# A change to a kernel

A Trainium2 kernel in raw Bass. Each change is traced through the code before it is run; then its result is given, and at the end why.

## The inputs

From the reference program:

~~~python
D_MODEL = 2048
BATCH = 1
SEQ = 256
DEPTH = 2
CHUNK = 64
QBLOCK = 128
N_A_LAYERS = DEPTH // 2
N_B_LAYERS = DEPTH - N_A_LAYERS
EXPAND = 2
W_A = EXPAND * D_MODEL
POOL_WINDOWS = (2, 4, 8, 16)
N_POOL_GROUPS = len(POOL_WINDOWS)
G_A = W_A // N_POOL_GROUPS
N_HEADS = 16
QK_NOPE = 128
QK_ROPE = 64
QK_HEAD = QK_NOPE + QK_ROPE
V_HEAD = 128
KV_LORA = 512
Q_LORA = 512
W_B = N_HEADS * V_HEAD
ROPE_THETA = 10000.0
EPS = 1e-6
DEPTH_2 = 1
HEAD_DIM = 64
A_HEADS = 16
A_KV_HEADS = 2
WINDOW = 128
BLOCK = 128
B_HEADS = 16
KV_RANK = 256
IDX_HEADS = 16
IDX_DIM = 64
TOPK_MAX = 256
NUM_BUCKETS = 32
MAX_DISTANCE = 128
D_FF = 5632
CONV_WIDTH = 3
NEG_INF = -1e30
IDX_SCALE = IDX_DIM ** -0.5 * IDX_HEADS ** -0.5
MIX_WIDTH = (A_HEADS + B_HEADS) * HEAD_DIM
A_Q = A_HEADS * HEAD_DIM
A_KV = A_KV_HEADS * HEAD_DIM
B_Q = B_HEADS * HEAD_DIM
I_Q = IDX_HEADS * IDX_DIM
IN_WIDTH = A_Q + 2 * A_KV + B_Q + KV_RANK + I_Q + IDX_DIM + IDX_HEADS
_drawn_inputs = setup_inputs
def setup_inputs(seed=0):
    out = dict(first_inputs(seed))
    for name, value in second_inputs(seed + 1).items():
        if name != "x":
            out[name + "_2"] = value
    return out
def setup_inputs(seed=0):
    import zlib
    import numpy as np
    out = dict(_drawn_inputs(seed))
    spreads = {}
    factors = {'a_norm_g': 3.294,
     'a_scale': 4.562,
     'kv_norm_g': 8.0,
     'kv_latent_g': 8.0,
     'k_norm_g': 8.0,
     'b_norm_g': 8.0,
     'b_q_latent_g': 8.0,
     'b_q_norm_g': 8.0,
     'norm_attn_2': 17.196,
     'attn_sinks_2': 64.0,
     'kv_norm_2': 64.0,
     'norm_ffn_2': 33.792,
     'conv_b_2': 62.104,
     'norm_final_2': 7.812,
     'b_mod_2': 3.54,
     'rel_bias_2': 8.0}
    for name, (base, spread) in spreads.items():
        noise = np.random.default_rng([zlib.crc32(name.encode()), seed]).standard_normal(out[name].shape)
        drawn = base * np.exp(spread * noise) if base else spread * noise
        out[name] = __import__('jax').numpy.asarray(drawn.astype(out[name].dtype))
    for name, factor in factors.items():
        out[name] = (out[name] * factor).astype(out[name].dtype)
    return out
~~~

## The kernel

This version passes the check below. Parts that the changes do not touch are left out, as marked.

~~~python
from contextlib import ExitStack
import numpy as np
import concourse.bass as bass
from concourse import mybir
F32 = mybir.dt.float32
F32R = mybir.dt.float32r
I32 = mybir.dt.int32
ALU = mybir.AluOpType
ACT = mybir.ActivationFunctionType
AX = mybir.AxisListType
P = 128
TOK = 256
HALVES = TOK // P
D = 2048
KD = D // P
# ... lines 16 to 22 left out
HEADS = 16
# ... lines 24 to 27 left out
HD = 64
TILES = HEADS * HD // P
# ... lines 30 to 34 left out
DFF = 5632
KF = DFF // P
FBLOCKS = DFF // 512
IDX_SCALE = HD ** -0.5 * HEADS ** -0.5
COL_QA, COL_KA, COL_VA, COL_QB, COL_C, COL_QI, COL_KW = 0, 1024, 1152, 1280, 2304, 2560, 3584
# ... lines 40 to 46 stand in the diff
SLAB_N = 512
SLAB = SLAB_K * SLAB_N
SC = P + TOK
V_A_NORM, V_A_SCALE, V_KV_NORM, V_KV_LAT, V_B_NORM, V_Q_LAT = 0, 16, 48, 64, 68, 84
V_NORM_ATTN, V_C, V_KV_NORM2, V_KN, V_QN, V_KR, V_QR, V_KRS, V_QRS = 88, 104, 120, 122, 123, 124, 125, 126, 127
V_BMOD, V_NORM_FFN, V_NORM_FIN, V_CONV, V_CONVB = 128, 224, 240, 256, 256 + 3 * KF
V_ROWS = V_CONVB + KF
# ... lines 54 to 88 left out
    cols, at = {}, 0
# ... lines 90 to 94 left out
LOW, MOD_AT, W_AT, MID, H_AT, FAR = 16512, 73824, 82048, 114816, 148288, 181056
MOD_RING = 3
MOD_RAW_AT = SB_END - MOD_RING * 4096
GROUP_AT = [0] + [40 + 56 * g for g in range(GROUPS)]
GATE_AT = [16, 72, 128, 168]
GATED_AT = [40, 96, 152, 192]
# ... lines 101 to 109 stand in the diff
        due = max(due, x + min(y - x, (n - a) * (y - x) // (b - a))) if n >= a else due
    return due
def pair_at(n):
    return PAIRS_AT + 8 * n
def is_query(k):
    return PAIRS_AT <= k < OUT_AT and (k - PAIRS_AT) % 8 in (2, 3)
def ff_at(i):
    return FF_AT + (16 + 24 * (i - 1) if i else 0)
class Count:
# ... lines 119 to 124 left out
    def total(self):
        return self.k
    def slot(self, ring):
        return self.k % ring
    def turn(self, ring, add=0):
        return self.k // ring + add
def two_block_kernel(nc, t, out, cols):
    fixed = ExitStack()
    with fixed:
        def home(start, end):
            at = [start]
            def sb(name, shape, dt=F32):
                tile = nc.alloc_sbuf_tensor_at(name, shape, dt, offset=at[0])
                at[0] += -(-4 * int(np.prod(shape[1:])) // 32) * 32
                assert at[0] <= end, (name, at[0], end)
                return tile
            return sb
        def sem(name):
            return fixed.enter_context(nc.semaphore(name))
# ... lines 144 to 146 left out
        tmp = [low(f"tmp{s}", [P, 4, TOK]) for s in range(2)]
        table = low("table", [P, cols["mask_rows"][0]])
        vec = low("vec", [P, V_ROWS])
        ones = low("ones", [P, TOK])
# ... lines 151 to 156 left out
        silu_c = low("silu_c", [P, KD])
# ... lines 158 to 165 left out
        x_inv = low("x_inv", [P, HALVES])
        warm = low("warm", [P, 1])
# ... lines 168 to 172 left out
        h_hi = h_sb("h_hi", [P, KD, TOK], F32R)
        h_lo = h_sb("h_lo", [P, KD, TOK], F32R)
# ... lines 175 to 179 left out
        acc = [fixed.enter_context(nc.psum_tensor(f"acc{s}", [P, 4, TOK], F32)) for s in range(2)]
        sums = fixed.enter_context(nc.psum_tensor("sums", [P, 2, 512], F32))
        side = fixed.enter_context(nc.psum_tensor("side", [P, 2, 512], F32))
# ... lines 183 to 190 left out
        rows = [mid(f"vec_rows{s}", [P, P]) for s in range(4)]
# ... lines 192 to 227 left out
        far = home(FAR + 16384, MOD_RAW_AT - 1024)
# ... lines 229 to 231 left out
        q_lo = far("q_lo", [P, 4, TOK], F32R)
        m_kinv = far("m_kinv", [P, 2 * TOK])
        mid = home(MID, H_AT)
# ... lines 235 to 241 stand in the diff
        ki_dup = sin
        ka_dup = far("ka_dup", [P, 2, TOK])
        va_tok = rms_inv[:, :].rearrange("p (h d) -> p h d", h=HALVES)
        wi_tok = far("wi_tok", [P, HALVES, HEADS])
        probT = [far(f"probT{s}", [P, 2, SC]) for s in range(2)]
        idx, idx_work = probT[0][:, 0, :], probT[1][:, 0, :]
        top8 = far("top8", [P, HALVES, 8])
        quota = far("quota", [P, HALVES])
# ... lines 250 to 261 left out
        y_tok = [mid(f"y_tok{m}", [P, HALVES, 512]) for m in range(4)]
# ... lines 263 to 265 left out
        raw_landed = [sem(f"raw_landed{s}") for s in range(RING)]
        hi_ready = sem("hi_ready")
        lo_ready = sem("lo_ready")
        slab_used = sem("slab_used")
        acc_taken = [sem(f"acc_taken{s}") for s in range(2)]
        ident_in, table_in, vec_in, rel_in, pos_in, bias_in, bias_out, sinks_in = map(sem, (
# ... lines 272 to 278 stand in the diff
        x_ready = sem("x_ready")
        x_squared, x_meaned, x_diag, x_spread = map(sem, ("x_squared", "x_meaned", "x_diag", "x_spread"))
        sq_added = sem("sq_added")
        sq_ready, sq_summed, std_ready, norm_ready, h_hi_ready, h_lo_ready = map(sem, (
            "sq_ready", "sq_summed", "std_ready", "norm_ready", "h_hi_ready", "h_lo_ready"))
        pool_ready, pool_hi_ready, pool_lo_ready = map(sem, ("pool_ready", "pool_hi_ready", "pool_lo_ready"))
        y_hi_ready, y_lo_ready = map(sem, ("y_hi_ready", "y_lo_ready"))
        csilu_ready, mod_summed, mod_ready = map(sem, ("csilu_ready", "mod_summed", "mod_ready"))
        mod_landed = [sem(f"mod_landed{s}") for s in range(MOD_RING)]
        lat_sq, lat_stat, lat_std, lat_norm, lat_hi_ready, lat_lo_ready = map(sem, (
            "lat_sq", "lat_stat", "lat_std", "lat_norm", "lat_hi_ready", "lat_lo_ready"))
        angle_ready, trig_ready, kr_ready, kr_done = map(sem, ("angle_ready", "trig_ready", "kr_ready", "kr_done"))
        m_ksq, m_sq, m_swapped, m_folded, gate_in, gate_ready, m_stat, m_std, m_recip, m_diag_ready, m_spread, m_kinv_ready, m_qk, m_score, m_max_ready, m_exp, m_prob_ready, \
            m_turned, m_turned_in, m_pv, m_out_ready, m_mix_hi, mix_lo = map(sem, (
                "m_ksq", "m_sq", "m_swapped", "m_folded", "gate_in", "gate_ready", "m_stat", "m_std", "m_recip", "m_diag_ready", "m_spread", "m_kinv_ready", "m_qk", "m_score", "m_max_ready",
                "m_exp", "m_prob_ready", "m_turned", "m_turned_in", "m_pv", "m_out_ready", "m_mix_hi", "mix_lo"))
        side_done, side_taken = map(sem, ("side_done", "side_taken"))
        idx_dots, idx_relu, idx_added = map(sem, ("idx_dots", "idx_relu", "idx_added"))
        att = []
        for kind in ("win", "sel"):
            att.append({n: sem(f"{kind}_{n}") for n in (
                "score", "max", "exp", "inv", "prob", "turned", "turned_in", "pv", "mix_hi", "mix_lo")})
        conv_silu_ready, f_hi_ready, f_lo_ready = map(sem, ("conv_silu_ready", "f_hi_ready", "f_lo_ready"))
        fin_ready, fin_turned, fin_inv = map(sem, ("fin_ready", "fin_turned", "fin_inv"))
        y_copied = sem("y_copied")
        y_scaled = [sem(f"y_scaled{m}") for m in range(4)]
        y_stored = sem("y_stored")
        dve_step = sem("dve_step")
        mod_used = sem("mod_used")
# ... lines 308 to 319 left out
        def _(sp):
            slabs, mod_loads = Count(), Count()
            def load_mod():
                while mod_loads.total() < MOD_RING or mod_loads.total() < min(6 * MOD_TILES, MOD_RING + mod_due(slabs.total() - RING - 1)):
                    n = mod_loads.total()
                    v, j, slot = n // MOD_TILES, n % MOD_TILES, n % MOD_RING
                    if n >= MOD_RING:
                        sp.wait_ge(mod_used, n + 1 - MOD_RING)
                    sp.dma_start(mod_raw[slot][:, :], t["w_mod_2"][0][(j // 2) * P:(j // 2 + 1) * P, bass.ds(v * D + (j % 2) * 1024, 1024)])\
                        .then_inc(mod_landed[slot], 16)
                    mod_loads.step()
            def load(src, k, n):
                sp.wait_ge(lo_ready, slabs.value(1))
# ... lines 333 to 337 left out
            def load_heads(src):
                sp.wait_ge(lo_ready, slabs.value(1))
# ... lines 340 to 360 left out
            def bias_load(kind, h):
                if h == 0:
# ... lines 363 to 365 left out
                    else:
                        sp.wait_ge(att[0]["max"], TILES)
# ... lines 368 to 384 left out
            def late_vectors():
                taps = t["conv_w_2"][0].rearrange("w (r c) -> (w r) c", c=P)
                sp.dma_start(rows[1][0:96, :], t["b_mod_2"][0].rearrange("(r c) -> r c", c=P)).then_inc(vec_in, 16)
                sp.dma_start(rows[1][96:112, :], t["norm_ffn_2"][0].rearrange("(r c) -> r c", c=P)).then_inc(vec_in, 16)
                sp.dma_start(rows[1][112:128, :], t["norm_final_2"].rearrange("(r c) -> r c", c=P)).then_inc(vec_in, 16)
                sp.dma_start(rows[2][:, :], taps[0:P, :]).then_inc(vec_in, 16)
                sp.dma_start(rows[3][0:3 * KF - P, :], taps[P:3 * KF, :]).then_inc(vec_in, 16)
                sp.dma_start(rows[3][3 * KF - P:4 * KF - P, :], t["conv_b_2"][0].rearrange("(r c) -> r c", c=P)).then_inc(vec_in, 16)
# ... lines 393 to 456 left out
            for i in range(FBLOCKS // 2):
                for a in range(2):
                    ff_up(i * 2 + (a + 1))
# ... lines 460 to 466 stand in the diff
        @block.gpsimd
        def _(gp):
            for row, swapped, g in ((V_KR, V_KRS, t["k_norm_g"]), (V_QR, V_QRS, t["b_q_norm_g"][0])):
                for rep in range(2):
                    gp.dma_start(rows[0][row:row + 1, rep * ROPE:(rep + 1) * ROPE], g[NOPE:QK].unsqueeze(0)).then_inc(rope_rows_in, 16)
                    for half in range(2):
                        lo = rep * ROPE + half * (ROPE // 2)
                        frm = NOPE + (1 - half) * (ROPE // 2)
                        gp.dma_start(rows[0][swapped:swapped + 1, lo:lo + ROPE // 2],
                                     g[frm:frm + ROPE // 2].unsqueeze(0)).then_inc(rope_rows_in, 16)
# ... lines 477 to 485 left out
            def scale(kind):
# ... lines 487 to 496 left out
        def _(act):
            slabs, done, macros, groups, lats = (Count() for _ in range(5))
            def split(n):
                for _ in range(n):
                    s = slabs.slot(RING)
                    act.wait_ge(raw_landed[s], slabs.turn(RING, 1) * 16)
                    act.wait_ge(slab_used, slabs.value(1))
# ... lines 504 to 510 left out
            def product(n):
                done.step(n)
                act.wait_ge(slab_used, done.value(RING))
                s = macros.slot(2)
                return s
            def taken(ins):
                ins.then_inc(acc_taken[macros.slot(2)], 1)
                macros.step()
            vec_src = [
                (0, V_A_NORM, 16, t["a_norm_g"][0]), (0, V_A_SCALE, 32, t["a_scale"][0]), (0, V_KV_NORM, 16, t["kv_norm_g"]),
# ... lines 521 to 528 stand in the diff
            def square(m, o):
                act.activation(o[:, :, :], xT[:, 4 * m:4 * m + 4, :], ACT.Square).then_inc(sq_ready, 1)
            def square_added(m):
                by = macros.total() - 4 + m
                act.wait_ge(acc_taken[by % 2], by // 2 + 2)
                if m >= 2:
                    act.wait_ge(sq_added, sq_adds.value(m - 1))
                square(m, tmp[min(m, 1)])
            def root():
                groups.step()
                act.wait_ge(sq_summed, groups.value())
                act.activation(rms_std[:, :], rms_sum, ACT.Sqrt, bias=eps[:, :], scale=1.0 / D).then_inc(std_ready, 1)
# ... lines 541 to 557 left out
            for m in range(4):
                act.wait_ge(x_in[m], 16)
                for half in range(HALVES):
                    o = flat(tmp[half][:, :, :]) if m < 2 else mod_acc[:, half * 1024:(half + 1) * 1024]
                    last = act.activation(o[:, m % 2 * 512:(m % 2 + 1) * 512], x_tok[:, half, m * 512:(m + 1) * 512],
                                          ACT.Square, accum_out=x_sq[:, half, m:m + 1])
                last.then_inc(x_squared, 1)
            split(1)
# ... lines 566 to 577 stand in the diff
            def pooled_hi(q):
                pools.step()
                act.wait_ge(pool_ready, pools.value())
                act.activation(pool_hi[:, 4 * q:4 * q + 4, :], tmp[q][:, :, :], ACT.Copy).then_inc(pool_hi_ready, 1)
            def gate_silu(q):
                s = product(8)
                taken(act.activation(gate_a[:, 4 * q:4 * q + 4, :], acc[s][:, :, :], ACT.Silu))
            def y_split(g, q):
                done.step(4)
                act.wait_ge(acc_taken[macros.slot(2)], macros.turn(2, 2))
                macros.step()
                hi = y_two[g == 2][0]
                act.activation(hi[:, 4 * q:4 * q + 4, :], tmp[q][:, :, :], ACT.Copy).then_inc(y_hi_ready, 1)
# ... lines 591 to 627 left out
            def after_taken():
                act.wait_ge(acc_taken[macros.slot(2)], macros.turn(2, 2))
# ... lines 630 to 634 left out
            def latent_root(k):
                act.wait_ge(lat_stat, lats.value())
                act.activation(rms_std[:, :], lat_sum, ACT.Sqrt, bias=eps[:, :], scale=1.0 / (k * P)).then_inc(lat_std, 1)
            def latent_hi(a, hi, k):
                act.wait_ge(lat_norm, lats.value())
                act.activation(hi[:, :, :], a[:, 0:k, :], ACT.Copy).then_inc(lat_hi_ready, 1)
# ... lines 641 to 674 left out
            def m_stage_k(slot):
# ... lines 676 to 679 left out
                act.activation(tmp[0][:, 0:2, :], acc[s][:, 0:2, :], ACT.Square).then_inc(m_ksq, 1)
            def m_stage_q():
# ... lines 682 to 684 left out
                act.activation(qr_sq[:, :], acc[s][:, 2, :], ACT.Square).then_inc(m_sq, 1)
                return s
            def m_swap(s):
                act.wait_ge(m_qk, pairs.value(1))
                swap_halves(qr_swap, (acc[s][0:ROPE, 2, :], acc[s][ROPE:P, 2, :])).then_inc(m_swapped, 1)
                pairs.step()
            def m_roots():
                act.wait_ge(m_stat, pairs.value())
                act.activation(m_root[:, :], m_squares, ACT.Sqrt, bias=eps[:, :], scale=1.0 / QK).then_inc(m_std, 1)
# ... lines 694 to 698 left out
            def m_turn_in():
                act.wait_ge(m_turned, heads.value())
                act.activation(m_probT[:, :, :], sums[:, :, 0:SC], ACT.Copy).then_inc(m_turned_in, 1)
            def m_spread_in():
                act.wait_ge(m_spread, pairs.value())
                act.activation(m_kinv[:, :], sums[:, 1, :], ACT.Copy, scale=QK ** -0.5).then_inc(m_kinv_ready, 1)
            def m_silu(p):
                act.wait_ge(gate_in, p + 2)
                act.activation(gate_b[:, 2 * p:2 * p + 4, :], gate_b[:, 2 * p:2 * p + 4, :], ACT.Silu).then_inc(gate_ready, 1)
            def m_hi(p, n=1):
                act.wait_ge(m_out_ready, p + n)
                c = slice(2 * p, 2 * (p + n))
                act.activation(h_hi[:, c, :], gate_b[:, c, :], ACT.Copy).then_inc(m_mix_hi, 1)
# ... lines 712 to 750 left out
            split_to(OUT_AT + 9)
            m_exps()
            split_to(OUT_AT + 11)
            m_turn_in()
            split_to(OUT_AT + 14)
            m_hi(PAIRS - 1)
            done.step(32)
# ... lines 758 to 765 stand in the diff
            def take_proj(m):
                s = product(8)
                taken(act.activation(proj[:, 4 * m:4 * m + 4, :], acc[s][:, :, :], ACT.Copy))
            def attention_step(kind, q, at):
                sm = att[kind]
                if 0 <= q - 2:
# ... lines 772 to 774 left out
                    act.activation(o, sums[:, 0, 0:TOK], ACT.Copy).then_inc(sm["mix_hi"], 1)
                split_to(at + 4)
                if 0 <= q - 1 < TILES:
                    p = q - 1
                    act.wait_ge(sm["turned"], p + 1)
                    act.activation(probT[p % 2][:, :, :], sums[:, :, 0:SC], ACT.Copy).then_inc(sm["turned_in"], 1)
# ... lines 781 to 806 left out
            for p in range(TILES):
# ... lines 808 to 811 left out
                act.activation(prob[p % AHEAD][:, :, :], side[:, :, 0:SC], ACT.Relu).then_inc(idx_relu, 1)
                if p == 3:
                    take_proj(4)
                    act.wait_ge(acc_taken[(macros.total() - 1) % 2], (macros.total() - 1) // 2 + 2)
                    act.activation(tmp[0][:, 0:2, :], proj[:, T_C:T_C + 2, :], ACT.Square).then_inc(lat_sq, 1)
# ... lines 817 to 822 left out
            act.wait_ge(att[0]["mix_hi"], TILES)
            for u in range(2):
                act.activation(h_hi[:, 4 * u:4 * u + 4, :], proj[:, 4 * u:4 * u + 4, :], ACT.Copy).then_inc(win_split, 1)
# ... lines 826 to 835 left out
            split_to(SEL_AT + 3)
            for q in range(TILES + 2):
                attention_step(1, q, SEL_AT + 2 * q)
                if q <= TILES:
                    split_to(SEL_AT + 2 * q + 5)
            done.step(16)
# ... lines 842 to 849 stand in the diff
            def ff_u():
                act.wait_ge(acc_taken[macros.slot(2)], macros.turn(2, 2))
                macros.step()
                act.activation(conv_silu[:, :, :], conv[:, :, :], ACT.Silu).then_inc(conv_silu_ready, 1)
            def ff_g(a):
                act.wait_ge(acc_taken[macros.slot(2)], macros.turn(2, 2))
                macros.step()
                act.activation(f_hi[a][:, :, :], f_raw[:, :, :], ACT.Copy).then_inc(f_hi_ready, 1)
# ... lines 858 to 870 left out
            act.activation(y_tok[0][:, :, :], side[:, :, :], ACT.Copy).then_inc(y_copied, 1)
            square_added(3)
            act.wait_ge(fin_turned, 2)
            act.activation(y_tok[1][:, :, :], side[:, :, :], ACT.Copy).then_inc(y_copied, 1)
            groups.step()
            act.wait_ge(sq_summed, groups.value())
            act.activation(x_ms[:, :], sums[:, 0, 0:HALVES], ACT.Sqrt, bias=eps[:, :], scale=1.0 / D).then_inc(std_ready, 1)
            act.wait_ge(fin_turned, 3)
            act.wait_ge(fin_inv, 1)
# ... lines 880 to 885 stand in the diff
            dve.sem_inc(lo_ready, RING)
            for s in acc_taken:
                dve.sem_inc(s, 1)
            for s in (mod_ready, m_qk):
# ... lines 890 to 895 left out
            def mod_tiles():
                while mod_at.total() < mod_due(slabs.total()):
                    n, j = mod_at.total(), mod_at.slot(MOD_TILES)
                    x, o = mod_raw[n % MOD_RING], mod_acc[:, j % 2 * 1024:(j % 2 + 1) * 1024]
                    dve.wait_ge(mod_landed[n % MOD_RING], mod_at.turn(MOD_RING, 1) * 16)
# ... lines 901 to 909 left out
            def split(n):
                for _ in range(n):
                    s = slabs.slot(RING)
                    dve.wait_ge(hi_ready, slabs.value(1))
# ... lines 914 to 925 left out
            def taken(ins):
                ins.then_inc(acc_taken[macros.slot(2)], 1)
# ... lines 928 to 932 left out
            for m in range(4):
                dve.wait_ge(x_turned, m + 1)
                dve.tensor_copy(xT[:, 4 * m:4 * m + 4, :], acc[m % 2][:, :, :]).then_inc(x_ready, 1)
# ... lines 936 to 942 left out
                last = dve.tensor_scalar(rms_std[:, half * P:(half + 1) * P], tab("ident"), x_inv[:, half:half + 1], None, ALU.mult)
# ... lines 944 to 972 left out
            def norm(first, gain, shift=None, inv=rms_inv[:, :]):
# ... lines 974 to 976 left out
                for j in range(KD // 2):
                    low(j)
                    if j + 2 < KD // 2:
                        scaled(j + 2)
            sq_adds, squares = Count(), Count()
            def add_squares(m):
                if m >= 2:
                    dve.wait_ge(sq_added, sq_adds.value())
                dve.wait_ge(sq_ready, squares.value(m + 1))
# ... lines 986 to 992 stand in the diff
            scaled, low = norm_parts(0, lambda c: col(V_A_NORM + c), inv=rms_sum)
            scaled(0)
            scaled(1)
            for j in range(KD // 2):
                low(j)
                split(1)
# ... lines 999 to 1004 stand in the diff
                    taken(dve.tensor_tensor(xT[:, bass.ds(m, 4), :], acc[s][:, :, :], xT[:, bass.ds(m, 4), :], ALU.add))
                else:
                    for n in range(4):
                        x = flat(xT[:, bass.ds(m + n, 1), :])
                        last = dve.scalar_tensor_tensor(x, acc[s][:, n, :], mod[:, scale, bass.ds(m + n, 1)], x, ALU.mult, ALU.add)
                    taken(last)
            mods = Count()
            def take_mod(v):
                mods.step()
                dve.wait_ge(mod_summed, mods.value())
                m = flat(mod[:, bass.ds(v, 1), :])
                dve.tensor_tensor(m, mod_cols, vec[:, bass.ds(v * KD + V_BMOD, KD)], ALU.add).then_inc(mod_ready, 1)
            dve.wait_ge(table_in, 16)
            dve.wait_ge(csilu_ready, 1)
            pools, ys = Count(), Count()
            def split_to(n):
                split(n - slabs.total())
            def pool(g, q):
# ... lines 1023 to 1031 left out
                dve.scalar_tensor_tensor(tmp[q][:, :, :], tmp[q][:, :, :], tab("rwindow", g, g + 1),
                                         acc[s][:, :, :], ALU.mult, ALU.subtract).then_inc(acc_taken[s], 1)
                dve.wait_ge(acc_taken[s], macros.turn(2, 2))
                macros.step()
                dve.tensor_copy(tmp[q][:, :, 0:PAD], first16[:, :, :]).then_inc(pool_ready, 1)
            def pooled_lo(q):
# ... lines 1038 to 1040 left out
                dve.tensor_tensor(pool_lo[:, c, :], tmp[q][:, :, :], f32(pool_hi[:, c, :]), ALU.subtract).then_inc(pool_lo_ready, 1)
# ... lines 1042 to 1047 left out
            def y_low(g, q):
# ... lines 1049 to 1052 left out
                dve.tensor_tensor(lo[:, c, :], tmp[q][:, :, :], f32(hi[:, c, :]), ALU.subtract).then_inc(y_lo_ready, 1)
# ... lines 1054 to 1071 left out
            def gated(g):
                at = GATED_AT[g]
                split_to(at)
                for _ in range(2):
                    done.step(8)
                    dve.wait_ge(acc_taken[macros.slot(2)], macros.turn(2, 2))
# ... lines 1078 to 1109 left out
            def added():
                by = macros.total() - 1
                dve.wait_ge(acc_taken[by % 2], by // 2 + 2)
# ... lines 1113 to 1168 left out
            dve.tensor_copy(lines[:, :], side[0:2 * HEADS, 1, 0:SC]).then_inc(line_ready, 1)
# ... lines 1170 to 1172 left out
            def take_gates(p):
# ... lines 1174 to 1176 left out
                dve.wait_ge(acc_taken[(macros.total() - 1) % 2], (macros.total() - 1) // 2 + 2)
# ... lines 1178 to 1182 left out
            def m_take_q(slot):
# ... lines 1184 to 1189 left out
                dve.tensor_tensor(qr[slot][:, :], qr[slot][:, :], qr_swap[:, :], ALU.add).then_inc(m_qk, 1)
# ... lines 1191 to 1227 left out
            def m_low(p, n=1):
# ... lines 1229 to 1231 left out
                dve.tensor_tensor(h_lo[:, c, :], gate_b[:, c, :], f32(h_hi[:, c, :]), ALU.subtract).then_inc(mix_lo, 1)
            for n in range(PAIRS):
# ... lines 1234 to 1257 left out
                if n == 5:
                    take_mod(3)
            split_to(OUT_AT + 7)
            m_low(PAIRS - 2)
            split_to(OUT_AT + 8)
            m_soft()
            split_to(OUT_AT + 10)
            m_scale()
            split_to(OUT_AT + 14)
# ... lines 1267 to 1278 stand in the diff
            dve.wait_ge(mod_ready, 6)
            dve.scalar_tensor_tensor(gain2[:, :], mod[:, 4, :], 1.0, col(V_NORM_FFN, KD), ALU.add, ALU.mult)
            done.step(58 + 4)
# ... lines 1282 to 1306 left out
            def mix_low(kind, p):
# ... lines 1308 to 1310 left out
                dve.tensor_tensor(h_lo[:, c, :], sums[:, 0, 0:TOK], f32(h_hi[:, c, :]), ALU.subtract).then_inc(sm["mix_lo"], 1)
            def windows_low(u):
                dve.wait_ge(win_split, u + 1)
                c = slice(4 * u, 4 * u + 4)
                dve.tensor_tensor(h_lo[:, c, :], proj[:, c, :], f32(h_hi[:, c, :]), ALU.subtract).then_inc(att[0]["mix_lo"], 1)
# ... lines 1316 to 1326 left out
            dve.tensor_copy(flat(va_tok), side[:, 1, 0:TOK]).then_inc(side_taken, 1)
# ... lines 1328 to 1341 left out
            for p in range(TILES):
                dve.wait_ge(idx_relu, p + 1)
# ... lines 1344 to 1354 left out
            latent_low(tmp[1], 2, lat_hi, lat_lo)
            link(dve.tensor_copy(idx_work[:, :], idx[:, :]))
            for r in range(TOPK // 8):
                for half, c in halves:
                    last = dve.max(top8[:, half, :], idx_work[:, c])
                link(last)
                if r < TOPK // 8 - 1:
                    for half, c in halves:
# ... lines 1363 to 1370 stand in the diff
            for half, c in halves:
                thr = top8[:, half, 7:8]
                dve.tensor_scalar(idx_work[:, c], idx[:, c], thr, None, ALU.is_gt)
                last = dve.tensor_scalar(equal[:, c], idx[:, c], thr, None, ALU.is_equal)
            link(last)
            for half, c in halves:
                dve.tensor_reduce(quota[:, half:half + 1], idx_work[:, c], AX.X, ALU.add)
                last = dve.tensor_tensor_scan(cum[:, c], ones[:, 0:c.stop - c.start], equal[:, c], 0.0, ALU.mult, ALU.add)
# ... lines 1379 to 1385 left out
            split_to(SEL_AT + 3)
            dve.wait_ge(bias_in, 16 * 2 * HEADS)
            for q in range(TILES + 2):
                attention_step(1, q, SEL_AT + 2 * q)
                if q % 2 == 0 and q < TILES:
                    add_product(4, 2 * q, scale=2)
# ... lines 1392 to 1405 stand in the diff
                s = product(8)
                def tap(w, n):
                    return col(V_CONV + w * KF + i * 4 + n)
                for n in range(4):
                    last = dve.tensor_scalar(conv[:, n, :], acc[s][:, n, :], tap(2, n), col(V_CONVB + i * 4 + n), ALU.mult, ALU.add)
                link(last)
                for n in range(4):
                    last = dve.scalar_tensor_tensor(conv[:, n, 1:TOK], acc[s][:, n, 0:TOK - 1], tap(1, n), conv[:, n, 1:TOK], ALU.mult, ALU.add)
# ... lines 1414 to 1424 left out
            for i in range(FBLOCKS):
# ... lines 1426 to 1430 left out
                ff_low(i % 2)
                if i:
# ... lines 1433 to 1441 stand in the diff
                    last = dve.tensor_scalar(x_gained[m][:, n, :], xT[:, 4 * m + n, :], col(V_NORM_FIN + 4 * m + n), None, ALU.mult)
                last.then_inc(fin_ready, 1)
                if m in (1, 2):
                    add_squares(m)
            norms.step()
# ... lines 1447 to 1457 stand in the diff
            last.then_inc(y_scaled[3], 1)
        @block.tensor
        def _(pe):
            slabs, macros, groups, h_groups, lats = (Count() for _ in range(5))
            pe.sem_inc(slab_used, RING)
            pe.sem_inc(m_pv, 2)
            ident = tab("ident")
            def mm(o, lhsT, rhs, start=False, stop=False):
                return pe.matmul(o, lhsT, rhs, start=start, stop=stop, skip_group_check=True)
            def w_slot(k, n):
# ... lines 1468 to 1470 left out
                pe.wait_ge(lo_ready, slabs.value(RING + 1))
                return hi, lo
            def set_free():
                s = macros.slot(2)
                pe.wait_ge(acc_taken[s], macros.turn(2, 1))
                macros.step()
                return s
            def gemm(n_slabs, x_hi, x_lo, tiles, k=SLAB_K, n=SLAB_N, before=None, x0=0, between=None, a=None, parts=None):
                if a is None:
                    a = acc[set_free()]
                for s in parts or range(n_slabs):
                    w = slabs.slot(RING)
                    hi = w_hi[w][:, 0:k * n].rearrange("p (k n) -> p k n", k=k)
                    lo = w_lo[w][:, 0:k * n].rearrange("p (k n) -> p k n", k=k)
                    if before:
                        before(s)
                    pe.wait_ge(hi_ready, slabs.value(1))
                    for i, (c0, rows) in enumerate(tiles):
                        for kk in range(k):
                            x = s * k + kk + x0
                            first = s == 0 and kk == 0 and i % 2 == 0
                            mm(a[0:rows, i, :], hi[:, kk, c0:c0 + rows], x_hi[:, x, :], start=first)
                            mm(a[0:rows, i, :], hi[:, kk, c0:c0 + rows], x_lo[:, x, :])
                        if between:
                            between(s)
                    pe.wait_ge(lo_ready, slabs.value(RING + 1))
                    for i, (c0, rows) in enumerate(tiles):
                        for kk in range(k):
                            x = s * k + kk + x0
                            end = s == n_slabs - 1 and kk == k - 1 and (i % 2 == 1 or i == len(tiles) - 1)
                            last = mm(a[0:rows, i, :], lo[:, kk, c0:c0 + rows], x_hi[:, x, :], stop=end)
                    last.then_inc(slab_used, 1)
# ... lines 1503 to 1519 stand in the diff
                def before(s):
                    pe.wait_ge(h_lo_ready, base + s + 1)
                return before
            pe.wait_ge(ident_in, 16)
            for m in range(4):
# ... lines 1525 to 1527 left out
                for n in range(4):
                    for half in range(HALVES):
# ... lines 1530 to 1543 stand in the diff
                pe.wait_ge(mod_used, mods.value() * MOD_TILES)
                if mods.total() > 1:
                    pe.wait_ge(mod_ready, mods.value())
                for n in range(KD):
                    last = mm(mod_cols[:, n:n + 1], mod_acc[:, n * P:(n + 1) * P], ones[:, 0:1], start=n == 0, stop=n == KD - 1)
                last.then_inc(mod_summed, 1)
            def mod_columns(per=1, guard=None):
                mods.step()
                at = Count()
                def between(s):
                    for _ in range(per):
                        n = at.total()
                        if n == KD:
                            return
                        if n == 0:
                            pe.wait_ge(mod_used, mods.value() * MOD_TILES)
                            pe.wait_ge(mod_ready, mods.value())
                            if guard:
                                guard()
                        last = mm(mod_cols[:, n:n + 1], mod_acc[:, n * P:(n + 1) * P], ones[:, 0:1], start=n == 0, stop=n == KD - 1)
                        if n == KD - 1:
                            last.then_inc(mod_summed, 1)
                        at.step()
                return between
# ... lines 1568 to 1574 left out
            def pool_out(g, sums_at=None):
                hi, lo = y_two[g == 2]
                for m in range(4):
                    gemm(4, hi, lo, four, before=gated, between=mod_columns() if m == sums_at else None)
                ys.step(2)
# ... lines 1580 to 1585 stand in the diff
                    gemm(8, h_hi, h_lo, four)
                for m in range(2):
                    gemm(4, pool_hi, pool_lo, four, before=pooled)
# ... lines 1589 to 1591 left out
            gemm(8, hk_hi, hk_lo, four, before=h_ready(8))
# ... lines 1593 to 1605 left out
            mm(side[0:2 * HEADS, 1, 0:SC], rel[0:CAUSAL_ROW + 1, :], tab("onehot", rows=CAUSAL_ROW + 1), start=True, stop=True).then_inc(line_sum, 1)
# ... lines 1607 to 1648 left out
            def turn(o, pr):
                for e in range(2):
                    for b in range(3):
                        c = slice(b * P, (b + 1) * P)
                        last = pe.transpose(o[:, e, c], pr[:, e, c], ident)
                return last
# ... lines 1655 to 1658 left out
            def m_turn():
                pe.wait_ge(m_prob_ready, heads.value())
                turn(sums, m_prob).then_inc(m_turned, 1)
# ... lines 1662 to 1679 left out
            def m_spreads():
                pe.wait_ge(m_diag_ready, pairs.value())
                mm(sums[:, 1, :], ones[:, 0:P], m_diag[:, :], start=True, stop=True).then_inc(m_spread, 1)
                heads.step()
            def stages(n):
                def before(s):
# ... lines 1686 to 1720 left out
            a0 = gemm(8, h_hi, h_lo, four, before=mixed_first, parts=range(7))
            a1 = gemm(8, h_hi, h_lo, four, before=mixed_second, parts=range(7))
            gemm(8, h_hi, h_lo, four, before=mixed_first, a=a0, parts=(7,))
# ... lines 1724 to 1731 stand in the diff
                        d = slice(e * HD, (e + 1) * HD)
                        last = mm(o[:, e, lo:lo + n], q[d, lo:lo + P], k[d, 0:n], start=lo == 0, stop=lo == P)
                return last
            def scores(kind, p):
                if p >= 1:
                    pe.wait_ge(att[kind]["max"], p)
                q, k = (proj[:, p, :], ka_dup[:, p // 4, :]) if kind == 0 else (proj[:, T_QB + p, :], kb[:, p, :])
                tile_scores(side, q, k).then_inc(att[kind]["score"], 1)
            def turned(kind, p):
# ... lines 1741 to 1744 left out
                turn(sums, prob[p % AHEAD]).then_inc(sm["turned"], 1)
# ... lines 1746 to 1764 left out
            def dup_keys():
                by = macros.total() - 2
                pe.wait_ge(acc_taken[by % 2], by // 2 + 2)
                pe.wait_ge(mod_ready, 6)
# ... lines 1769 to 1774 left out
            def index_keys():
                by = macros.total() - 2
                pe.wait_ge(acc_taken[by % 2], by // 2 + 2)
                pe.wait_ge(att[0]["max"], TILES)
# ... lines 1779 to 1783 left out
            def index_dots(p):
                if p == 0:
                    pe.wait_ge(side_taken, 2)
                else:
                    pe.wait_ge(idx_relu, p)
                tile_scores(side, proj[:, T_QI + p, :], ki_dup).then_inc(idx_dots, 1)
            def mixing(s):
# ... lines 1791 to 1796 left out
                if 0 <= k - WIN_AT < 2 * TILES + 3:
                    attention_step(0, k - WIN_AT)
                if k == KEYS_AT:
                    index_keys()
                if 0 <= k - DOTS_AT < TILES:
                    index_dots(k - DOTS_AT)
# ... lines 1803 to 1825 stand in the diff
                hi, lo = w_slot(1, SLAB)
                for i in range(TILES):
                    if r == 0 and i == 4:
                        sets.append(set_free())
                    o = acc[sets[i // 4]][:, i % 4, :]
                    c = slice(i * P, (i + 1) * P)
                    mm(o, hi[:, 0, c], lat_hi[:, r, :], start=r == 0 and i % 2 == 0)
# ... lines 1833 to 1856 left out
            def selected(s):
                mixing(s)
                pe.wait_ge(att[1]["mix_lo"], 2 * s + 2)
            a0 = gemm(4, h_hi, h_lo, four, x0=TILES, before=selected, parts=(0, 1))
            a1 = gemm(4, h_hi, h_lo, four, x0=TILES, before=selected, parts=(0, 1))
            for part in (2, 3):
                for a in (a0, a1):
# ... lines 1864 to 1870 stand in the diff
                    gemm(8, h_hi, h_lo, four, before=before)
            def ff_down(a):
                ffs.step()
                pe.wait_ge(f_lo_ready, ffs.value())
                for m in range(4):
                    gemm(2, f_hi[a], f_lo[a], four)
# ... lines 1877 to 1899 left out
            pe.wait_ge(y_copied, 1)
# ... lines 1901 to 1905 left out
            token_squares(tmp[1], False, True).then_inc(sq_summed, 1)
# ... lines 1907 to 1924 left out
~~~

## The check

Each version is built for the chip and then run in the instruction-level simulator with its race detector on. The run must end, and the outputs must be finite and agree with the reference within bounds. A version can fail by a data race, a semaphore race, a deadlock, NaN or inf, wrong values, a read of memory that it has not written, or a refusal by the build. The simulator fills memory that was never written with NaN and refuses most reads of bytes that still belong to an earlier tile.

## Change 1, to the kernel above

~~~diff
--- before.py
+++ after.py
@@ -40,7 +40,7 @@
 KW = HD + HEADS
 T_KA, T_VA, T_QB, T_C, T_QI = COL_KA // P, COL_VA // P, COL_QB // P, COL_C // P, COL_QI // P
 PROJ = COL_KW // P
-N_VEC = 17
+N_FIRST, N_LATE = 11, 6
 RING = 4
 AHEAD = 3
 SLAB_K = 2
@@ -101,9 +101,9 @@
 MOD_TILES = 2 * KD
 KV_AT, GATES_AT, PAIRS_AT, OUT_AT, IN2_AT, MIX_AT, FF_AT = 224, 241, 245, 305, 337, 399, 431
 LINES_AT, BIAS_STORE_AT, BIAS_LOAD_AT, BIAS_NEXT_AT = 250, 257, 327, 390
-DUP_AT, WIN_AT, KEYS_AT, DOTS_AT, LAT_AT, MOD_COLS_AT, SEL_AT = 363, 365, 382, 384, 389, 393, 403
+DUP_AT, WIN_AT, KEYS_AT, DOTS_AT, LAT_AT, SEL_AT = 363, 365, 382, 384, 389, 403
 MOD_PACE = ((16, 0), (62, 32), (74, 32), (122, 64), (134, 64), (188, 96), (202, 96), (214, 104), (241, 104), (285, 128),
-            (294, 128), (314, 148), (324, 148), (336, 160), (341, 160), (361, 179), (384, 192))
+            (294, 128), (314, 148), (324, 148), (336, 160), (341, 160), (363, 176), (385, 186), (396, 192))
 def mod_due(n):
     due = 0
     for (a, x), (b, y) in zip(MOD_PACE, MOD_PACE[1:]):
@@ -235,7 +235,7 @@
         proj = mid("proj", [P, PROJ, TOK])
         lat_hi = mid("lat_hi", [P, 2, TOK], F32R)
         lat_lo = mid("lat_lo", [P, 2, TOK], F32R)
-        kb = home(MOD_AT, W_AT)("kb", [P, TILES, TOK])
+        kb = proj[:, T_QI:T_QI + TILES, :]
         far = home(FAR, MOD_RAW_AT)
         bias = far("bias", [P, HEADS, TOK])
         kiwi = far("kiwi", [KW, TOK])
@@ -272,7 +272,7 @@
             "ident_in", "table_in", "vec_in", "rel_in", "pos_in", "bias_in", "bias_out", "sinks_in"))
         lines_out = sem("lines_out")
         win_split = sem("win_split")
-        rope_rows_in = sem("rope_rows_in")
+        rope_rows_in, first_in = sem("rope_rows_in"), sem("first_in")
         x_in = [sem(f"x_in{m}") for m in range(4)]
         const_set, x_turned, vec_turned, vec_ready, line_sum, line_ready = map(sem, (
             "const_set", "x_turned", "vec_turned", "vec_ready", "line_sum", "line_ready"))
@@ -460,7 +460,7 @@
                     ff_down(i * 2 + a)
             ff_down(FBLOCKS - 1)
             out_v = out[0].rearrange("(h p) d -> p h d", p=P)
-            for m in range(4):
+            for m in (0, 2, 3, 1):
                 sp.wait_ge(y_scaled[m], 1)
                 sp.dma_start(out_v[:, :, m * 512:(m + 1) * 512], y_tok[m][:, :, :]).then_inc(y_stored, 16)
             sp.wait_ge(y_stored, 64)
@@ -521,8 +521,9 @@
                 (0, V_KV_LAT, 4, t["kv_latent_g"]), (0, V_B_NORM, 16, t["b_norm_g"][0]), (0, V_Q_LAT, 4, t["b_q_latent_g"][0]),
                 (0, V_NORM_ATTN, 16, t["norm_attn_2"][0]), (0, V_C, 16, t["c_2"][0]), (0, V_KV_NORM2, 2, t["kv_norm_2"][0]),
                 (0, V_KN, 1, t["k_norm_g"][0:NOPE]), (0, V_QN, 1, t["b_q_norm_g"][0, 0:NOPE])]
+            assert len(vec_src) == N_FIRST
             for r, at, n, v in vec_src:
-                act.dma_start(rows[r][at:at + n, :], v.rearrange("(r c) -> r c", c=P)).then_inc(vec_in, 16)
+                act.dma_start(rows[r][at:at + n, :], v.rearrange("(r c) -> r c", c=P)).then_inc(first_in, 16)
             def sqrt_table():
                 act.activation(warm[:, :], eps[:, :], ACT.Sqrt)
             sq_adds = Count()
@@ -566,12 +567,12 @@
             act.wait_ge(x_meaned, 1)
             act.activation(x_ms[:, :], x_ms[:, :], ACT.Sqrt, bias=eps[:, :], scale=1.0 / D).then_inc(std_ready, 1)
             split(RING - 1)
-            act.wait_ge(vec_ready, 1)
-            act.activation(silu_c[:, :], vec[:, V_C:V_C + KD], ACT.Silu).then_inc(csilu_ready, 1)
             for j in range(KD // 2):
                 h_part(j)
                 if j >= 3:
                     split(1)
+            act.wait_ge(vec_ready, 1)
+            act.activation(silu_c[:, :], vec[:, V_C:V_C + KD], ACT.Silu).then_inc(csilu_ready, 1)
             pools = Count()
             def split_to(n):
                 split(n - slabs.total())
@@ -758,8 +759,9 @@
             macros.step(4)
             sqrt_table()
             for m in range(4):
-                split_to(OUT_AT + (20, 21, 29, 36)[m])
+                split_to(OUT_AT + (20, 21, 29, 33)[m])
                 square_added(m)
+            split_to(OUT_AT + 36)
             sq_adds.step(2)
             root()
             h_split(0)
@@ -842,8 +844,9 @@
             macros.step(4)
             sqrt_table()
             for m in range(4):
-                split_to(MIX_AT + (28, 29, 33, 36)[m])
+                split_to(MIX_AT + (28, 29, 33, 33)[m])
                 square_added(m)
+            split_to(MIX_AT + 36)
             sq_adds.step(2)
             root()
             h_split(3)
@@ -880,6 +883,10 @@
             for half in range(HALVES):
                 last = act.activation(y_tok[2][:, half, :], acc_banks[macros.slot(2)][:, half, :], ACT.Copy, scale=x_inv[:, half:half + 1])
             last.then_inc(y_scaled[2], 1)
+            act.wait_ge(y_copied, 2)
+            for half in range(HALVES):
+                last = act.activation(y_tok[1][:, half, :], y_tok[1][:, half, :], ACT.Copy, scale=x_inv[:, half:half + 1])
+            last.then_inc(y_scaled[1], 1)
         @block.vector
         def _(dve):
             slabs, done, macros, norms, lats, steps = (Count() for _ in range(6))
@@ -986,7 +993,7 @@
                 sq_adds.step()
                 dve.tensor_tensor(tmp[0][:, :, :], tmp[0][:, :, :], tmp[1][:, :, :], ALU.add).then_inc(sq_added, 1)
             dve.wait_ge(vec_turned, 1)
-            dve.tensor_copy(vec[:, :], side[:, 0, 0:V_ROWS]).then_inc(vec_ready, 1)
+            dve.tensor_copy(vec[:, 0:P], side[:, 0, 0:P]).then_inc(vec_ready, 1)
             norms.step()
             dve.wait_ge(vec_ready, 1)
             dve.wait_ge(x_spread, 1)
@@ -999,6 +1006,8 @@
                 if j + 2 < KD // 2:
                     scaled(j + 2)
             link(dve.memset(csum[:, :, 0:PAD], 0.0))
+            dve.wait_ge(vec_turned, 2)
+            dve.tensor_copy(vec[:, P:V_ROWS], side[:, 1, 0:V_ROWS - P]).then_inc(vec_ready, 1)
             def add_product(n_slabs, m, scale=None):
                 s = product(n_slabs)
                 if scale is None:
@@ -1267,12 +1276,13 @@
             m_gate(PAIRS - 1)
             m_low(PAIRS - 1)
             for m in range(4):
-                split_to(OUT_AT + (19, 20, 28, 36)[m])
+                split_to(OUT_AT + (19, 20, 28, 33)[m])
                 add_product((15, 1, 8, 8)[m], 4 * m)
                 if m in (1, 2):
                     split(2)
                     add_squares(m)
             squares.step(4)
+            split_to(OUT_AT + 36)
             norm_root()
             norm(24, lambda c: gain1[:, c:c + 1], shift=0)
             take_mod(4)
@@ -1363,8 +1373,6 @@
                         last = dve.match_replace(idx_work[:, c], top8[:, half, :], idx_work[:, c], -3e38)
                     link(last)
                 split(1)
-                if r == 1:
-                    take_mod(5)
                 if r in (3, 4):
                     windows_low(r - 3)
             cum, equal = prob[0][:, 0, :], prob[0][:, 1, :]
@@ -1392,14 +1400,17 @@
                 if q <= TILES:
                     split_to(SEL_AT + 2 * q + 5)
             for m in range(4):
-                split_to(MIX_AT + (27, 28, 32, 36)[m])
+                split_to(MIX_AT + (27, 28, 32, 33)[m])
                 add_product((7, 1, 4, 4)[m], 4 * m, scale=2)
                 if m in (1, 2):
                     split(2)
                     add_squares(m)
             squares.step(4)
+            split_to(MIX_AT + 36)
             norm_root()
             norm(32, lambda c: gain2[:, c:c + 1], shift=3)
+            take_mod(5)
+            dve.wait_ge(mod_ready, 7)
             ffs = Count()
             def ff_conv(i):
                 ffs.step()
@@ -1433,9 +1444,9 @@
                     for m in range(4):
                         split_to(ff_at(i) + 22 + 2 * m)
                         add_product(2, 4 * m, scale=5)
-            split_to(FF_AT + 24 * FBLOCKS)
             dve.wait_ge(f_lo_ready, FBLOCKS)
             for m in range(4):
+                split_to(FF_AT + 24 * FBLOCKS - (2, 0, 0, 0)[m])
                 add_product(2, 4 * m, scale=5)
                 added()
                 for n in range(4):
@@ -1447,11 +1458,10 @@
             dve.wait_ge(std_ready, norms.value())
             dve.reciprocal(x_inv[:, :], x_ms[:, :]).then_inc(fin_inv, 1)
             dve.wait_ge(fin_inv, 1)
-            for m in range(2):
-                dve.wait_ge(y_copied, m + 1)
-                for half in range(HALVES):
-                    last = dve.tensor_scalar(y_tok[m][:, half, :], y_tok[m][:, half, :], x_inv[:, half:half + 1], None, ALU.mult)
-                last.then_inc(y_scaled[m], 1)
+            dve.wait_ge(y_copied, 1)
+            for half in range(HALVES):
+                last = dve.tensor_scalar(y_tok[0][:, half, :], y_tok[0][:, half, :], x_inv[:, half:half + 1], None, ALU.mult)
+            last.then_inc(y_scaled[0], 1)
             dve.wait_ge(fin_turned, 4)
             for half in range(HALVES):
                 last = dve.tensor_scalar(y_tok[3][:, half, :], acc_banks[(macros.total() + 1) % 2][:, half, :], x_inv[:, half:half + 1], None, ALU.mult)
@@ -1503,17 +1513,23 @@
                     slabs.step()
                 return a
             four = [(i * P, P) for i in range(4)]
+            def warm_up(n):
+                o = acc[macros.slot(2)][:, 0, :]
+                pe.wait_ge(acc_taken[macros.slot(2)], macros.turn(2, 1))
+                for _ in range(n):
+                    mm(o, ones[:, 0:P], ones[:, :], start=True, stop=True)
             def sum_squares(k_tiles, o, x, first, end):
                 for n in range(k_tiles):
                     last = mm(o, ones[:, 0:P], x[:, n, :], start=first and n == 0, stop=end and n == k_tiles - 1)
                 return last
             squares, sq_adds = Count(), Count()
-            def norm_sums(buffers, adds):
+            def norm_sums(buffers, adds, warm=0):
                 squares.step(4)
                 sq_adds.step(adds)
                 pe.wait_ge(sq_added, sq_adds.value())
                 for b in buffers[:-1]:
                     sum_squares(4, rms_sum, b, True, False)
+                warm_up(warm)
                 pe.wait_ge(sq_ready, squares.value())
                 sum_squares(4, rms_sum, buffers[-1], len(buffers) == 1, True).then_inc(sq_summed, 1)
             def h_ready(base):
@@ -1530,14 +1546,19 @@
                         c = (4 * m + n) * P
                         last = pe.transpose(acc[m % 2][:, n, half * P:(half + 1) * P], x_tok[:, half, c:c + P], ident)
                 last.then_inc(x_turned, 1)
-            pe.wait_ge(vec_in, 16 * N_VEC)
+            pe.wait_ge(first_in, 16 * N_FIRST)
             pe.wait_ge(rope_rows_in, 16 * 12)
-            for r, n in enumerate((P, P, P, V_ROWS - 3 * P)):
-                last = pe.transpose(side[:, 0, r * P:r * P + n], rows[r][0:n, :], ident[0:n, 0:n])
-            last.then_inc(vec_turned, 1)
+            pe.transpose(side[:, 0, 0:P], rows[0][:, :], ident).then_inc(vec_turned, 1)
             pe.wait_ge(const_set, 1)
             pe.wait_ge(x_diag, 1)
             mm(rms_sum, ones[:, 0:P], rms_std[:, :], start=True, stop=True).then_inc(x_spread, 1)
+            warm_up(7)
+            def late_vectors():
+                pe.wait_ge(vec_in, 16 * N_LATE)
+                pe.wait_ge(vec_ready, 1)
+                for r, n in ((1, P), (2, P), (3, V_ROWS - 3 * P)):
+                    last = pe.transpose(side[:, 1, (r - 1) * P:(r - 1) * P + n], rows[r][0:n, :], ident[0:n, 0:n])
+                last.then_inc(vec_turned, 1)
             mods = Count()
             def mod_sum():
                 mods.step()
@@ -1580,6 +1601,8 @@
             for g in range(GROUPS):
                 for m in range(2):
                     gemm(8, h_hi, h_lo, four, before=h_ready(0))
+                    if g == 0 and m == 0:
+                        late_vectors()
                 if 0 < g < GROUPS - 1:
                     pool_out(g - 1, sums_at=2)
                 for m in range(2):
@@ -1724,8 +1747,9 @@
             gemm(8, h_hi, h_lo, four, a=a1, parts=(7,))
             for m in range(2, 4):
                 gemm(8, h_hi, h_lo, four)
-            norm_sums(tmp, 2)
+            norm_sums(tmp, 2, warm=6)
             mod_sum()
+            warm_up(5)
             def tile_scores(o, q, k):
                 for lo, n in ((0, P), (P, TOK)):
                     for e in range(2):
@@ -1803,23 +1827,17 @@
                 if k == LAT_AT:
                     latent_sum(tmp[0], 2)
                 if k == SEL_AT:
-                    pe.wait_ge(mod_ready, 7)
+                    pe.wait_ge(idx_relu, TILES)
                     pe.wait_ge(lat_std, 3)
                 if 0 <= k - SEL_AT < 2 * TILES + 3:
                     attention_step(1, k - SEL_AT)
-            def index_read():
-                pe.wait_ge(idx_relu, TILES)
-            columns = mod_columns(4, index_read)
-            def columns_at(s):
-                if slabs.total() == MOD_COLS_AT:
-                    columns(s)
             for m in range(3):
                 gemm(8, h_hi, h_lo, four, before=h_ready(24))
             for m in range(2):
                 gemm(8, h_hi, h_lo, four, before=mixing)
             gemm(2, h_hi, h_lo, [(0, KW)], k=8, n=KW, before=mixing)
-            gemm(8, h_hi, h_lo, four, before=mixing)
-            gemm(8, h_hi, h_lo, four, before=mixing, between=columns_at)
+            for m in range(2):
+                gemm(8, h_hi, h_lo, four, before=mixing)
             pe.wait_ge(lat_lo_ready, 3)
             sets = [set_free()]
             for r in range(2):
@@ -1864,7 +1882,9 @@
                     gemm(4, h_hi, h_lo, four, x0=TILES, before=selected, a=a, parts=(part,))
             for m in range(2, 4):
                 gemm(4, h_hi, h_lo, four, x0=TILES)
-            norm_sums(tmp, 2)
+            norm_sums(tmp, 2, warm=6)
+            mod_sum()
+            warm_up(5)
             ffs = Count()
             def ff_up(before=None):
                 for m in range(2):
~~~

### Trace

1. Hunks in order.
 - `N_VEC = 17` becomes `N_FIRST, N_LATE = 11, 6`; `MOD_COLS_AT` goes and the tail of `MOD_PACE` changes.
 - `kb` moves from the `MOD_AT` home into `proj[:, T_QI:T_QI + TILES, :]`.
 - New semaphore `first_in`; output stores go in order 0, 2, 3, 1.
 - ACT: vector DMAs count on `first_in`; the `silu_c` activation moves after the `h_part` loop.
 - ACT: split targets before `square_added(3)` drop from 36 to 33 in both norms, with `split_to(...+36)` after the loop. `y_tok[1]` scaling moves to ACT.
 - DVE: `vec` is copied in two parts (`side` bank 0, then bank 1); m=3 targets drop to 33 in both norms; `take_mod(5)` moves after `norm(32)`; the last splits and output scaling move.
 - PE: `warm_up` on `acc`, `late_vectors`, `mod_sum` after the second norm, and `idx_relu` in place of `mod_ready` 7 at `SEL_AT`.

2. Vector counts. `vec_src` prints 11 entries, and SP's `late_vectors` prints 6 increments of `vec_in`. Row 0 holds 16+32+16+4+16+4+16+16+2+1+1 = 124 rows plus four rope rows, 128 in all. `V_ROWS` = 256+132+44 = 432, so the late part is 304 columns, inside the 512 of bank 1. `silu_c` reads columns 104 to 119, covered by the first copy.

3. Can `late_vectors` lock up? PE reaches it after 8 slabs. DVE waits `vec_turned` 2 only after its eight `low(j)`/`split(1)` trips, so the eight lo halves exist. The SP issue point is unchanged, and the old PE waited for all 17 loads before `x_spread`, so those DMAs never depended on later DVE work. No cycle here.

4. Is `vec[:, P:]` read by `take_mod` without a wait on `vec_ready` 2? `take_mod` waits `mod_summed`, whose PE producer waits `mod_used` for 32 tiles, and those increments come from DVE instructions behind the copy. Vector is strict FIFO by the Trainium skill's PSUM page, so the chain covers the copy. Whether `rows[1..3]` share bytes with something written during the first gemm depends on omitted allocation lines.

5. `warm_up(7)` writes `acc[0]` with `macros` = 0; `acc_taken[0] >= 1` holds from the start. Could DVE still be copying x from `acc[0]`? PE has waited `x_diag`, which DVE produces after all four copies. In the norms, `warm_up` waits exactly what the next `set_free` waits. A later gemm begins with `start=first` in each bank, which clears the bits left behind.

6. `kb` now covers proj tiles 20 to 27. Selected queries are tiles 10 to 17 and latents 18 and 19. The last reads of tiles 20 to 27 are `index_dots` at slabs 384 to 391; the latent product that feeds `kb` starts on PE at slab 395. Its results therefore follow those reads. At 403, `idx_relu` at `TILES` frees `side` before the new scores.

7. Mod tiles: `MOD_PACE` reaches 192 at slab 396, so `mod_used` can reach 192 before PE's sixth `mod_sum` at slab 431. `take_mod(5)` brings `mod_ready` to 1+6 = 7, matching `dve.wait_ge(mod_ready, 7)`. The new slopes stay under one tile per slab, so SP's three-deep ring keeps ahead.

8. First norm, `OUT_AT`, with split totals relative to it.
 - DVE: 19, 20, then `split(2)` to 22; 28, then `split(2)` to 30; 33 for m=3.
 - ACT: 20, 21, 29, 33.
 - DVE at m=2 needs `hi_ready` for total 30. ACT stands at 29, squares m=2, then splits on to 33 before waiting for m=3. DVE reaches 30, adds the squares, goes to 33 and takes m=3. This closes.

9. Second norm, `MIX_AT` = 399. Both engines leave the attention loop at `SEL_AT + 2*9 + 4` = 425 = MIX+26.
 - DVE targets are `(27, 28, 32, 33)`. m=0: 27. m=1: 28, take, `split(2)` to 30. m=2: 32, take with `add_product(4, ...)`, then `split(2)` to 34.
 - ACT targets are `(28, 29, 33, 33)`. m=2: at 33, `square_added(2)`. m=3: `split_to(MIX_AT + 33)` splits nothing, then `square_added(3)`.
 - Can DVE get its 34th slab? DVE's split runs `dve.wait_ge(hi_ready, slabs.value(1))`, the hi half that ACT's split makes. ACT has made 33, and its next is in `split_to(MIX_AT + 36)`, placed after the loop.

10. Does `square_added(3)` really block ACT? After `macros.step(4)`, `by = macros.total() - 4 + 3` is the fourth product, and `act.wait_ge(acc_taken[by % 2], by // 2 + 2)` needs DVE's `taken` for it, given one initial increment. It also waits `sq_added` for the second addition. On DVE, both `add_squares(2)` and `add_product(4, 12, scale=2)` come after the `split(2)` of m=2. So ACT waits for DVE's m=3 take, and DVE waits for ACT's 34th hi half.

11. Can another engine break it? PE increments `slab_used` and turns products out, but makes neither `hi_ready` nor `acc_taken`. The initial `sem_inc` on `lo_ready` gives credit to `lo_ready` only. In the earlier version ACT's m=3 target was 36, so ACT passed 34 before blocking; the lower target removes that. The negative count at DVE's `split_to(MIX_AT + 33)` from 34 is harmless, but is never reached.

12. Output tail, briefly: `y_scaled[1]` is incremented on ACT after `y_copied` 2, and SP's order 0, 2, 3, 1 matches it. `fin_inv` is already waited on by ACT.

13. Ranking. The cycle at MIX+33/34 is independent of timing: ACT in `square_added(3)`, DVE in the second trip of `split(2)`. PE then waits for squares and SP for ring slots. The omitted placement of `rows` is the only earlier doubt, with no printed line against it. The forecast is a hang in the second norm.

Verdict before the run: it deadlocks (chance of passing: 4 in 100).

### Result

The version deadlocked.

~~~text
DeadlockException: Deadlock detected!
simulate(): machine quiescent with 41 timeline(s) still parked — deadlock:
  Core 0: DVE waits for ACT, ACT waits for DVE.
  Core 0: DVE is stuck at I-7728 (TensorTensor, kernel.py:925): hi_rea
~~~

## Trying a fix

Steps 9 and 10 found this: DVE at `I-7728`, line 925, wants a hi half, the name cut at `hi_rea`, likely `hi_ready`. It is the 34th after `MIX_AT`; ACT stops at 33 in `square_added(3)`. ACT must supply 34 there; DVE's order then stands.

~~~diff
--- before.py
+++ after.py
@@ -845,5 +845,5 @@
             sqrt_table()
             for m in range(4):
-                split_to(MIX_AT + (28, 29, 33, 33)[m])
+                split_to(MIX_AT + (28, 29, 33, 34)[m])
                 square_added(m)
             split_to(MIX_AT + 36)
~~~

With 34 hi halves, DVE finishes `split(2)`, adds the squares and takes the fourth product, which frees ACT. Slab 34 needs 30 slabs used, two into the last product, and those halves exist. DVE's `split_to(MIX_AT + 33)` becomes an empty loop. The first norm already closes at 30 against 33. The main risk is a fault behind the hang: the moved sixth modulation sum or the output tail, both on partly omitted lines. Chance of passing: 83 in 100.

The patched version passed the check.

The run confirms that one more hi half before `square_added(3)` ends the hang; the patched version was not run on a chip. The patch cures the fault and adds no wait. It gives up one slab of the change's earlier fourth squaring in the second norm: the target is 34, not 33, still below the old 36. The printed first norm needs no like edit. The other hunks were not tested alone. Line 925 stands among the left-out lines, so that it is the 34th trip of DVE's `split` is inferred from the cut name and the counts.

## Why change 1 failed

The rule comes from the code: before ACT blocks on an increment of DVE, it must have made every hi half that DVE consumes ahead of that increment. Before the change DVE split 36 ahead of its fourth take, and ACT's old target of 36 gave exactly that; now DVE needs 34 there and ACT made 33. The counts do not depend on timing, so by the code a chip would hang too (not run).

The trace in hindsight. The forecast of a hang in the second norm was right, and steps 9 and 10 decided it; both hold. Recounted: 403+18+4 = 425 = 399+26; the latent product starts at 337+24+16+2+16 = 395. For the simulator, the patched version's pass settles the doubt about `late_vectors` that step 4 left open, since that version keeps it. The placement of `rows` in steps 4 and 13 rested on left-out lines. Step 11's point that no other engine makes the missing hi half rested partly on omitted lines too; the message agrees with it.

To carry over. When a split target is lowered on one or both of two engines that share a slab pipeline, recount both cumulative totals, including extra `split(2)` calls: before the first engine waits for the second, it must have produced every half that the second consumes before its increment.
